# A change to a kernel

A Trainium2 kernel in raw Bass. Each change is traced through the code before it is run; then its result is given, and at the end why.

## The inputs

From the reference program:

~~~python
D_MODEL = 1024
BATCH = 1
SEQ = 512
DEPTH = 1
CHUNK = 64
N_MIXERS = 2
N_GDN_LAYERS = (DEPTH + N_MIXERS - 1) // N_MIXERS
N_SB_LAYERS = DEPTH // N_MIXERS
GDN_HEAD_DIM = 128
GDN_QK_HEADS = D_MODEL // GDN_HEAD_DIM
GDN_V_HEADS = 2 * GDN_QK_HEADS
GDN_KEY_DIM = GDN_QK_HEADS * GDN_HEAD_DIM
GDN_VAL_DIM = GDN_V_HEADS * GDN_HEAD_DIM
GDN_CONV_DIM = 2 * GDN_KEY_DIM + GDN_VAL_DIM
GDN_IN_DIM = GDN_CONV_DIM + GDN_VAL_DIM + 2 * GDN_V_HEADS
CONV_WIDTH = 4
SB_HEAD_DIM = 64
SB_HEADS = D_MODEL // SB_HEAD_DIM
Q_BLOCK = 128
FFN_HIDDEN = -(-(8 * D_MODEL) // (3 * 256)) * 256
EPS = 1e-6
kernel_name = "hybrid_gdn_stickbreaking_trunk"
_drawn_inputs = setup_inputs
def setup_inputs(seed: int = 0) -> dict:
    key = jax.random.key(seed)
    ks = jax.random.split(key, 20)
    nrm = jax.random.normal
    f32 = jnp.float32
    x = nrm(ks[0], (BATCH, SEQ, D_MODEL), f32)
    gdn_w_in = nrm(ks[1], (N_GDN_LAYERS, D_MODEL, GDN_IN_DIM), f32) * D_MODEL ** -0.5
    gdn_conv_w = nrm(ks[2], (N_GDN_LAYERS, GDN_CONV_DIM, CONV_WIDTH), f32) * CONV_WIDTH ** -0.5
    gdn_a_log = jnp.log(jax.random.uniform(ks[3], (N_GDN_LAYERS, GDN_V_HEADS), f32, 1.0, 16.0))
    dt = jnp.exp(jax.random.uniform(ks[4], (N_GDN_LAYERS, GDN_V_HEADS), f32,
                                    math.log(1e-3), math.log(1e-1)))
    gdn_dt_bias = dt + jnp.log(-jnp.expm1(-dt))
    gdn_norm_w = 1.0 + 0.02 * nrm(ks[5], (N_GDN_LAYERS, GDN_HEAD_DIM), f32)
    gdn_w_out = nrm(ks[6], (N_GDN_LAYERS, GDN_VAL_DIM, D_MODEL), f32) * GDN_VAL_DIM ** -0.5
    sb_w_qkv = nrm(ks[7], (N_SB_LAYERS, D_MODEL, 3 * D_MODEL), f32) * D_MODEL ** -0.5
    sb_w_o = nrm(ks[8], (N_SB_LAYERS, D_MODEL, D_MODEL), f32) * D_MODEL ** -0.5
    mix_norm_w = 1.0 + 0.02 * nrm(ks[9], (DEPTH, D_MODEL), f32)
    ffn_norm_w = 1.0 + 0.02 * nrm(ks[10], (DEPTH, D_MODEL), f32)
    ffn_w_gate = nrm(ks[11], (DEPTH, D_MODEL, FFN_HIDDEN), f32) * D_MODEL ** -0.5
    ffn_w_up = nrm(ks[12], (DEPTH, D_MODEL, FFN_HIDDEN), f32) * D_MODEL ** -0.5
    ffn_w_down = nrm(ks[13], (DEPTH, FFN_HIDDEN, D_MODEL), f32) * FFN_HIDDEN ** -0.5
    final_norm_w = 1.0 + 0.02 * nrm(ks[14], (D_MODEL,), f32)
    return {"x": x, "gdn_w_in": gdn_w_in, "gdn_conv_w": gdn_conv_w, "gdn_a_log": gdn_a_log,
            "gdn_dt_bias": gdn_dt_bias, "gdn_norm_w": gdn_norm_w, "gdn_w_out": gdn_w_out,
            "sb_w_qkv": sb_w_qkv, "sb_w_o": sb_w_o, "mix_norm_w": mix_norm_w,
            "ffn_norm_w": ffn_norm_w, "ffn_w_gate": ffn_w_gate, "ffn_w_up": ffn_w_up,
            "ffn_w_down": ffn_w_down, "final_norm_w": final_norm_w}
def setup_inputs(seed=0):
    import zlib
    import numpy as np
    out = dict(_drawn_inputs(seed))
    spreads = {}
    factors = {'gdn_norm_w': 4.45, 'mix_norm_w': 2.993, 'ffn_norm_w': 4.415, 'final_norm_w': 2.871}
    for name, (base, spread) in spreads.items():
        noise = np.random.default_rng([zlib.crc32(name.encode()), seed]).standard_normal(out[name].shape)
        drawn = base * np.exp(spread * noise) if base else spread * noise
        out[name] = __import__('jax').numpy.asarray(drawn.astype(out[name].dtype))
    for name, factor in factors.items():
        out[name] = (out[name] * factor).astype(out[name].dtype)
    return out
~~~

## The kernel

This version passes the check below. Parts that the changes do not touch are left out, as marked.

~~~python
from contextlib import ExitStack
import numpy as np
import concourse.bass as bass
from concourse import mybir
F32 = mybir.dt.float32
F32R = mybir.dt.float32r
ALU = mybir.AluOpType
ACT = mybir.ActivationFunctionType
P = 128
D = 1024
T = 512
NT = T // P
KD = D // P
HEADS = 16
GROUPS = HEADS // 2
CONV = 4
PADC = CONV - 1
FFN = 2816
KF = FFN // P
EPS = 1e-6
# ... lines 21 to 23 left out
LEVELS = (2, 3, 4, 5, 6, 7)
IDENT, TWO_IDENT, INCL, STRICT, PAIR = range(5)
LEVEL0 = 5
NCONST = LEVEL0 + len(LEVELS)
K_G, K_GC, K_NEG_EGC, K_DEC, K_EGL, K_BETA = range(6)
HALF = 4
RING = 4
SLOT_K = 6
UNITS_GROUP = 12
U_OUT = GROUPS * UNITS_GROUP
U_FFN = U_OUT + 4 * KD
# ... lines 35 to 56 stand in the diff
NLE_SET = "natural_log_exp_and_others"
def shape_constants():
    i = np.arange(P)
# ... lines 60 to 68 left out
def build(nc, x, w_in, conv_w, a_log, dt_bias, norm_w, w_out, mix_w, ffn_w, w_gate, w_up, w_down,
          fin_w, consts, out):
    with ExitStack() as ctx:
        def sem(name):
            return ctx.enter_context(nc.semaphore(name))
# ... lines 74 to 82 left out
        cst = sb("cst", [P, NCONST, P])
        ones = sb("ones", [P, P])
        cw = sb("cw", [P, GROUPS, 4, CONV])
# ... lines 86 to 100 left out
        raw = sb("raw", [P, 4, PADC + T])
        kq = sb("kq", [P, NT, 2, P])
        va_at = place[0]
        va = sb("va", [P, 2, T])
# ... lines 105 to 107 left out
        amat = sb("amat", [P, 2, NT, P])
# ... lines 109 to 111 left out
        dmat = sb("dmat", [P, 2, NT, P])
        xmat = sb("xmat", [P, 2, NT, P], F32R, at=d_at)
        emat = sb("emat", [P, 2, NT, P], at=d_at)
        dcmat = sb("dcmat", [P, 2, NT, P])
        ymat = sb("ymat", [P, 2, NT, P], F32R)
        p_at = place[0]
        pmat = sb("pmat", [P, 2, NT, P], F32R)
        yfin = sb("yfin", [P, 2, NT, P], at=p_at)
        rstd = sb("rstd", [P, 2, T], at=p_at)
        qhat = sb("qhat", [P, 2, NT, P])
        attn = sb("attn", [P, 2, NT, P])
        kdec = sb("kdec", [P, 2, NT, P])
        qk, ktok = attn[:, 1, :, :], kdec[:, 1, :, :]
        qsq = sb("qsq", [P, T])
        ksq = sb("ksq", [P, T])
# ... lines 127 to 130 left out
        gg = sb("gg", [P, 6, 2, NT])
        cwg = sb("cwg", [P, 4, CONV])
        s1 = sb("s1", [P, NT])
        rc = sb("rc", [P, NT])
        nk = sb("nk", [P, NT])
        cc = sb("cc", [P, 2, NT])
# ... lines 137 to 144 left out
        ss = sb("ss", [P, NT], at=work + 32768)
# ... lines 146 to 176 left out
        bank = [ctx.enter_context(nc.psum_tensor(f"bank{i}", [P, T], F32)) for i in range(8)]
        b4 = [b[:, :].rearrange("p (t i) -> p t i", i=P) for b in bank]
        ident = cst[:, IDENT, :]
        def over_tiles(table):
            return cst[:, table, :].unsqueeze(1).to_broadcast([P, NT, P])
        def per_token(col, n=NT):
            return col.unsqueeze(2).to_broadcast([P, n, P])
# ... lines 184 to 198 left out
        units_used = sem("units_used")
# ... lines 200 to 220 left out
        bc_done = sem("bc_done")
        ssq_done = sem("ssq_done")
        kk_done = sem("kk_done")
        kt_done = sem("kt_done")
# ... lines 225 to 231 stand in the diff
        z_done = sem("z_done")
        o_done = sem("o_done")
        sn_done = sem("sn_done")
        oss_done = sem("oss_done")
        evac_done = sem("evac_done")
        egrow_done = sem("egrow_done")
        dexp_done = sem("dexp_done")
        silu_done = sem("silu_done")
        vsilu_done = sem("vsilu_done")
        zsilu_done = sem("zsilu_done")
        sq_done = sem("sq_done")
        qk_copied = sem("qk_copied")
        ktok_copied = sem("ktok_copied")
        nkln_done = sem("nkln_done")
# ... lines 246 to 252 stand in the diff
        oln_done = sem("oln_done")
# ... lines 254 to 260 stand in the diff
        vconv_step = sem("vconv_step")
        vconv_done = sem("vconv_done")
        s1_done = sem("s1_done")
        c_chain = sem("c_chain")
# ... lines 265 to 270 stand in the diff
        y1_done = sem("y1_done")
        vn_done = sem("vn_done")
        pm_done = sem("pm_done")
# ... lines 274 to 276 left out
        osum_done = sem("osum_done")
        of_made = sem("of_made")
        fin_done = sem("fin_done")
# ... lines 280 to 309 left out
        nl = len(LEVELS)
# ... lines 311 to 379 left out
        def _(pool):
# ... lines 381 to 390 left out
            def group(g, first):
                for u in range(6):
# ... lines 393 to 396 left out
                    for hf in range(2):
                        m = 2 * u + hf
                        n = g * UNITS_GROUP + m
                        src = wraw[u // 2][:, HALF * hf:HALF * hf + HALF, (u % 2) * P:(u % 2 + 1) * P]
# ... lines 401 to 418 left out
            def pair(n0, half):
                for m in range(8):
                    up, f, hf = (m // 2) % 2, m // 4, m % 2
# ... lines 422 to 432 left out
        def _(pe):
# ... lines 434 to 459 left out
            def project(g, n, start=False):
                u, k, m = n // KD, n % KD, n // HALF
                if k == 0:
                    if u < 2 and not start:
                        pe.wait_ge(zsilu_done, g * 2 - (1 - u))
                    elif u == 1:
                        pe.wait_ge(bat_copied, 1)
                    elif u >= 2:
                        pe.wait_ge(evac_done, g * 4 + (u - 1))
                if k % HALF == 0:
                    pe.wait_ge(lo_ready, g * UNITS_GROUP + (m + 1))
                for j, (w, r) in enumerate(((wlo, h_hi), (whi, h_lo), (whi, h_hi))):
                    mm = nc.tensor.matmul(bank[6 + u % 2][:, :], w[m % RING][:, k % HALF, :], r[:, k, :],
                                          start=(k == 0 and j == 0), stop=(k == KD - 1 and j == 2))
                if k % HALF == HALF - 1:
                    mm.then_inc(units_used, 1)
            def out_slice(m):
# ... lines 477 to 483 left out
                for j, (w, r) in enumerate(((wlo, o_hi), (whi, o_lo), (whi, o_hi))):
# ... lines 485 to 488 left out
            for n in range(KD):
                project(0, n, True)
            pe.wait_ge(bat_copied, 1)
            for t in range(NT):
                mm = nc.tensor.transpose(b4[4][:, t, :], bat[:, t * P:(t + 1) * P], ident)
            mm.then_inc(ba_turned, 1)
            for k in range(KD):
# ... lines 496 to 498 left out
                for t in range(NT):
                    mm = nc.tensor.transpose(b4[k % 4][:, t, :], xs[:, t, k * P:(k + 1) * P], ident)
                mm.then_inc(xt_in_bank, 1)
                if k >= 2:
                    project(0, KD + k - 2, True)
            for n in range(KD + 6, 2 * KD):
                project(0, n, True)
            pe.wait_ge(ones_set, 1)
            pe.wait_ge(const_in, 16)
            pe.wait_ge(gate_dve, 6)
            gall = gates[:, K_G, :, :].rearrange("p h t -> p (h t)")
# ... lines 510 to 517 stand in the diff
                def fill(step):
                    for _ in range(plan[step]):
                        n = issued[0]
                        if n < Z_SLICES:
                            project(g, QKV_SLICES + n)
                        elif last and n < Z_SLICES + 48:
                            out_slice(n - Z_SLICES)
# ... lines 525 to 586 stand in the diff
                    mm.then_inc(res_done, 1)
                for a in range(2):
                    pe.wait_ge(vsilu_done, g * 2 + a + 1)
                    for t in range(NT):
                        mm = nc.tensor.transpose(b4[2 + a][:, t, :], va[:, a, t * P:(t + 1) * P], ident)
# ... lines 592 to 597 stand in the diff
                                              start=True, stop=True)
                    mm.then_inc(yf_done, 1)
                for t in range(NT):
                    if t > 0:
                        pe.wait_ge(s_done, g * 6 + 2 * t)
                        nc.tensor.matmul(bank[0][:, 0:2 * P], kq[:, t, 0, :],
                                         state[:, :, :].rearrange("p a i -> p (a i)"),
                                         start=True, stop=True).then_inc(ks_done, 1)
                    fill(f"z{t}")
# ... lines 607 to 617 left out
                    fill(f"s{t}")
                    if t > 0:
                        for a in range(2):
                            nc.tensor.matmul(b4[4 + a][:, t, :], state[:, a, :], qhat[:, a, t, :],
# ... lines 622 to 631 left out
                    if t == 0:
                        pe.wait_ge(qhat_done, g * 2 + 2)
                        pe.wait_ge(attn_done, g * 2 + 2)
                    for a in range(2):
# ... lines 636 to 643 stand in the diff
                fill("end")
            with pe.Fori(0, GROUPS - 1) as g:
                delta_rule(g, False)
            delta_rule(GROUPS - 1, True)
            def square_sum(c):
                pe.wait_ge(x1sq_done, c + 1)
                nc.tensor.matmul(bank[5][:, :], ones[:, :], sq[:, c % 4, :],
# ... lines 651 to 666 left out
            def ffn_tile(n0, up, f, par, free, first_pass=False):
                if free:
                    pe.wait_ge(prod_done if up else gs_done, f - 1)
                for hf in range(2):
                    pe.wait_ge(lo_ready, n0 + (hf + 1))
# ... lines 672 to 704 left out
            def finish_tile(c, s):
# ... lines 706 to 711 left out
                for t in range(NT):
                    dst = bank[t][:, (c % 4) * P:(c % 4 + 1) * P]
# ... lines 714 to 725 left out
        def _(act):
# ... lines 727 to 746 left out
            nc.scalar.activation(rs[:, :], rs[:, :], ACT.Exp, scale=-0.5).then_inc(rs_ready, 1)
            act.wait_ge(vec_in_bank, 1)
            nc.scalar.copy(vcol[:, :], bank[7][:, 0:3 * KD + 1]).then_inc(vec_done, 1)
            act.wait_ge(ba_in, 16)
            nc.scalar.copy(ba_hi[:, :, :], ba_raw[:, :, :]).then_inc(ba_hi_ready, 1)
            act.wait_ge(vec_done, 1)
            for k in range(KD):
                act.wait_ge(h_in_bank, k + 1)
                nc.scalar.activation(h_hi[:, k, :], bank[k % 4][:, :], ACT.Copy, scale=mixw[:, k:k + 1]).then_inc(h_hi_ready, 1)
            act.wait_ge(small_in, 96)
            nc.scalar.activation(ealog[:, :], alog[:, :], ACT.Exp).then_inc(gate_act, 1)
            act.wait_ge(ba_in_bank, 1)
            nc.scalar.copy(bat[:, :], bank[7][:, :]).then_inc(bat_copied, 1)
            act.wait_ge(ba_turned, 1)
            nc.scalar.activation(bt[:, :, :], b4[4][:, :, P - 32:P - 16], ACT.Exp, scale=-1.0).then_inc(gate_act, 1)
            act.wait_ge(gate_dve, 2)
            nc.scalar.activation(ab[:, :, :], ab[:, :, :], ACT.Exp, scale=-1.0).then_inc(gate_act, 1)
            act.wait_ge(gate_act, 3)
            nc.scalar.activation(ab[:, :, :], ab[:, :, :], ACT.Ln, bias=biases[:, B_ONE:B_ONE + 1]).then_inc(gate_act, 1)
            for k in range(KD):
                act.wait_ge(xt_in_bank, k + 1)
                nc.scalar.copy(xt[:, k, :], bank[k % 4][:, :]).then_inc(xt_copied, 1)
            def evac(g, u):
                act.wait_ge(units_used, g * UNITS_GROUP + 2 * (u + 1))
                nc.scalar.copy(raw[:, u, PADC:PADC + T], bank[6 + u % 2][:, :]).then_inc(evac_done, 1)
            act.wait_ge(sums_in_bank, 1)
            flat = [gates[:, k, :, :].rearrange("p h t -> p (h t)") for k in range(6)]
            nc.scalar.activation(flat[K_NEG_EGC], bank[5][:, 0:HEADS * NT], ACT.Exp).then_inc(gate_act, 1)
            nc.scalar.activation(flat[K_EGL], bank[5][:, HEADS * NT:2 * HEADS * NT], ACT.Exp).then_inc(gate_act, 1)
# ... lines 776 to 783 stand in the diff
                act.wait_ge(units_used, n - (RING - 1))
                nc.scalar.copy(whi[slot][:, 0:src.shape[1], :], src).then_inc(hi_ready, 1)
            def round_out(p):
                tile, src, loads = out_source(p)
                round_unit(U_OUT + p, p % RING, src, wo_in[tile % 4], loads)
            def round_o(k):
                act.wait_ge(fin_done, k + 1)
                nc.scalar.copy(o_hi[:, k, :], ost[:, k, :]).then_inc(o_hi_ready, 1)
            def delta_rule(g, last):
                plan = FILL_LAST if last else FILL
                taken = [0]
                def evac_before(step):
                    done = min(slices_before(plan, step), Z_SLICES if last else 48) // KD
                    while taken[0] < done:
                        u = taken[0]
                        if u < 2:
                            act.wait_ge(units_used, g * UNITS_GROUP + 2 * (u + 5))
                            nc.scalar.activation(sz[:, u, :], bank[6 + u][:, :], ACT.Silu).then_inc(zsilu_done, 1)
# ... lines 802 to 828 stand in the diff
                    nc.scalar.copy(amat_r[:, a, :, :], amat[:, a, :, :]).then_inc(ar_done, 1)
# ... lines 830 to 836 stand in the diff
                        for p in EXTRA_ROUND[lv][0]:
                            round_out(p)
# ... lines 839 to 841 left out
                            round_o(k)
                    if i == V_SILU_LEVEL:
# ... lines 844 to 857 stand in the diff
                    evac_before("f")
                    act.wait_ge(yf_done, g * 2 + a + 1)
                    nc.scalar.copy(yfin[:, a, :, :], b4[4 + a][:, :, :]).then_inc(yf_copied, 1)
                for t in range(NT):
                    evac_before(f"z{t}")
                    act.wait_ge(z_done, g * NT + t + 1)
# ... lines 864 to 875 stand in the diff
                                         scale=1.0 / P).then_inc(oln_done, 1)
                for a in range(2):
                    act.wait_ge(oln_done, g * 2 + a + 1)
                    nc.scalar.activation(rstd[:, a, :], rstd[:, a, :], ACT.Exp, scale=-0.5).then_inc(rstd_done, 1)
                evac_before("end")
            with act.Fori(0, GROUPS - 1) as g:
                delta_rule(g, False)
            delta_rule(GROUPS - 1, True)
# ... lines 884 to 888 left out
            def round_ffn(n0, half, m, first=False, loads=None):
                up, f, hf = (m // 2) % 2, m // 4, m % 2
                need = loads if m in (0, 2) else None
                round_unit(n0 + m, m % RING, wraw[2 * half + up][:, HALF * hf:HALF * hf + HALF, f * P:(f + 1) * P],
                           wf_in[2 * half + up] if need is not None else None, need)
            def take_x1(c):
# ... lines 895 to 897 left out
                nc.scalar.activation(sq[:, c % 4, :], xt[:, c, :], ACT.Square).then_inc(x1sq_done, 1)
                nc.scalar.activation(h2_hi[:, c, :], xt[:, c, :], ACT.Copy, scale=ffnw[:, c:c + 1]).then_inc(h2_hi_ready, 1)
# ... lines 900 to 963 left out
        def _(dve):
# ... lines 965 to 968 left out
            for k in range(KD):
                dve.wait_ge(h_hi_ready, k + 1)
                nc.vector.scalar_tensor_tensor(out=h_lo[:, k, :], in0=bank[k % 4][:, :], scalar=mixw[:, k:k + 1],
                                               in1=h_hi[:, k, :].bitcast(F32), op0=ALU.mult,
                                               op1=ALU.subtract).then_inc(h_lo_ready, 1)
            dve.wait_ge(small_in, 96)
            dve.wait_ge(gate_act, 2)
            nc.vector.tensor_tensor(yt[:, :, :], b4[4][:, :, P - 16:P], dtb[:, :].unsqueeze(1).to_broadcast([P, NT, HEADS]),
                                    ALU.add).then_inc(gate_dve, 1)
            dve.wait_ge(gate_dve, 1)
            nc.vector.scalar_tensor_tensor(out=ab[:, :, :], in0=yt[:, :, :], scalar=-1.0, in1=yt[:, :, :],
                                           op0=ALU.mult, op1=ALU.max).then_inc(gate_dve, 1)
            nc.vector.tensor_scalar(bt[:, :, :], bt[:, :, :], 1.0, None, ALU.add).then_inc(gate_dve, 1)
# ... lines 982 to 986 left out
            nc.vector.scalar_tensor_tensor(out=sp_[:, :, :], in0=yt[:, :, :], scalar=0.0, in1=ab[:, :, :],
                                           op0=ALU.max, op1=ALU.add).then_inc(gate_dve, 1)
            dve.wait_ge(gate_dve, 5)
            nc.vector.scalar_tensor_tensor(out=by_head[K_G], in0=sp_[:, :, :], scalar=-1.0,
                                           in1=ealog[:, :].unsqueeze(1).to_broadcast([P, NT, HEADS]),
                                           op0=ALU.mult, op1=ALU.mult).then_inc(gate_dve, 1)
            dve.wait_ge(gate_act, 6)
            nc.vector.tensor_copy(flat[K_GC], bank[5][:, 0:HEADS * NT]).then_inc(gate_dve, 1)
            nc.vector.tensor_scalar(flat[K_NEG_EGC], flat[K_NEG_EGC], -1.0, None, ALU.mult).then_inc(gate_dve, 1)
            dve.wait_ge(gate_dve, 7)
            nc.vector.tensor_tensor(gl_gc[:, :], bank[5][:, HEADS * NT:2 * HEADS * NT], flat[K_GC],
                                    ALU.subtract).then_inc(gate_dve, 1)
            dve.wait_ge(gate_act, 7)
# ... lines 1000 to 1035 stand in the diff
                nc.vector.tensor_tensor(cc[:, :, :], gg[:, K_BETA, :, :], rc[:, :].unsqueeze(1).to_broadcast([P, 2, NT]),
# ... lines 1037 to 1071 stand in the diff
                        for a in range(2):
# ... lines 1073 to 1084 stand in the diff
                        nc.vector.tensor_tensor(pmat[:, a, :, :], b4[a][:, :, :], over_tiles(LEVEL0 + i), ALU.mult).then_inc(pm_done, 1)
                    between_levels(i)
                for a in range(2):
                    dve.wait_ge(res_done, g * 2 + a + 1)
                    nc.vector.scalar_tensor_tensor(out=emat[:, a, :, :], in0=b4[a][:, :, :], scalar=-1.0, in1=over_tiles(TWO_IDENT),
                                                   op0=ALU.mult, op1=ALU.add).then_inc(e_done, 1)
                dve.wait_ge(nk_done, g + 1)
                for a in range(2):
                    dve.wait_ge(vt_done, g * 2 + 2)
                    nc.vector.tensor_tensor(vn[:, a, :, :], b4[2 + a][:, :, :], per_token(nk[:, :]), ALU.mult).then_inc(vn_done, 1)
                for t in range(NT):
                    if t > 0:
                        dve.wait_ge(ks_done, g * 3 + t)
                        for a in range(2):
# ... lines 1099 to 1104 stand in the diff
                            new = bank[2][:, a * P:(a + 1) * P]
                            if t == 0:
                                nc.vector.tensor_copy(state[:, a, :], new).then_inc(s_done, 1)
                            else:
# ... lines 1109 to 1121 stand in the diff
                                                   op0=ALU.mult, op1=ALU.mult).then_inc(of_made, 1)
                for a in range(2):
                    dve.wait_ge(of_made, g * 2 + a + 1)
                    dve.wait_ge(zsilu_done, g * 2 + a + 1)
                    nc.vector.tensor_tensor(ost[:, bass.ds(g * 2 + a, 1), :].squeeze(1), rstd[:, a, :], sz[:, a, :],
                                            ALU.mult).then_inc(fin_done, 1)
            with dve.Fori(0, GROUPS - 1) as g:
                delta_rule(g, False)
            delta_rule(GROUPS - 1, True)
            for c in range(KD):
                dve.wait_ge(units_used, U_OUT + 13 + c if c < 4 else U_OUT + 4 * (c + 1))
                nc.vector.tensor_tensor(xt[:, c, :], bank[OUT_BANK[c]][:, :], xt[:, c, :], ALU.add).then_inc(x1_done, 1)
                dve.wait_ge(h2_hi_ready, c + 1)
                nc.vector.scalar_tensor_tensor(out=h2_lo[:, c, :], in0=xt[:, c, :], scalar=ffnw[:, c:c + 1],
                                               in1=h2_hi[:, c, :].bitcast(F32), op0=ALU.mult,
                                               op1=ALU.subtract).then_inc(h2_lo_ready, 1)
            dve.wait_ge(rstd2_done, 1)
            def ffn_pair(f0, n0):
                for f in range(2):
                    dve.wait_ge(units_used, n0 + (4 * f + 2))
                    nc.vector.tensor_tensor(tmp[:, f, :], bank[f][:, :], rstd2[:, :], ALU.mult).then_inc(gs_done, 1)
                    dve.wait_ge(units_used, n0 + (4 * f + 4))
                    dve.wait_ge(sg_done, f0 + (f + 1))
                    nc.vector.tensor_tensor(tmp[:, f, :], bank[2 + f][:, :], tmp[:, f, :], ALU.mult).then_inc(prod_done, 1)
                    dve.wait_ge(prod_done, f0 + (f + 1))
                    nc.vector.tensor_tensor(tmp[:, f, :], tmp[:, f, :], rstd2[:, :], ALU.mult).then_inc(prod2_done, 1)
                    dve.wait_ge(act_hi_ready, f0 + (f + 1))
                    at = bass.ds(f0 + f, 1)
                    nc.vector.tensor_tensor(act_lo[:, at, :].squeeze(1), tmp[:, f, :], act_hi[:, at, :].squeeze(1).bitcast(F32),
                                            ALU.subtract).then_inc(act_lo_ready, 1)
# ... lines 1152 to 1178 left out
~~~

## The check

Each version is built for the chip and then run in the instruction-level simulator with its race detector on. The run must end, and the outputs must be finite and agree with the reference within bounds. A version can fail by a data race, a semaphore race, a deadlock, NaN or inf, wrong values, a read of memory that it has not written, or a refusal by the build. The simulator fills memory that was never written with NaN and refuses most reads of bytes that still belong to an earlier tile. The race detector takes semaphore waits and drains, with what follows from them, as order. Queue order serves between TensorE's matmuls and transposes, except in the row-tile case below; on another engine it does not order a compute instruction's write after an earlier compute instruction's read, whatever the distance. It also counts as data races, when nothing orders them, two engines on one PSUM bank and 32-partition quadrant, reads included; two matmuls from different row tiles of one tiling mode into one bank and quadrant; and two Pool instructions in which different Q7 cores both read or both write the same 16 partitions, the cores being counted from each operand's start partition. A wait on an engine's compute instruction covers its earlier compute instructions. Most reads of SBUF or PSUM bytes last written under another tensor's name are refused, padding included.

## Change 1, to the kernel above

~~~diff
--- before.py
+++ after.py
@@ -35,22 +35,21 @@
 U_DOWN = U_FFN + 4 * KF
 DOWN_K = (6, 6, 5, 5)
 Z_SLICES, QKV_SLICES = 16, 32
-FILL = {"ssq": 14, "kk": 1, "y0": 4, "y1": 1}
+FILL = {"kk": 10, "y0": 3, "y1": 2}
 for _l in LEVELS:
     FILL[f"p{_l}"] = 1
     FILL[f"x{_l}"] = 1
-FILL.update({"r": 1, "f": 1})
+FILL.update({"r": 2, "f": 3})
 for _t in range(NT):
     FILL[f"z{_t}"] = 1
     FILL[f"s{_t}"] = 1
-FILL["ss"] = 3
-FILL["end"] = 48
-FILL_LAST = {"ssq": 14, "kk": 1, "y0": 1, "y1": 0, "p2": 0, "x2": 0, "p3": 0, "x3": 1}
+FILL.update({"kn": 3, "ss": 2, "end": 48})
+FILL_LAST = {"kk": 15, "y0": 1, "y1": 0, "p2": 0, "x2": 0, "p3": 0, "x3": 1}
 for _l in LEVELS[2:]:
     FILL_LAST[f"p{_l}"] = 2
     FILL_LAST[f"x{_l}"] = 2
 FILL_LAST.update({"r": 1, "f": 1, "z0": 1, "s0": 1, "z1": 1, "s1": 1, "z2": 1, "s2": 0, "z3": 0, "s3": 0,
-                  "ss": 3, "end": 21})
+                  "kn": 0, "ss": 3, "end": 21})
 EXTRA_ROUND = {2: ((0,), (0, 1)), 3: ((1,), (2, 3)), 4: ((2,), (4, 5)), 5: ((), (6, 7, 8, 9)),
                6: ((3,), (10, 11)), 7: ((4,), (12, 13))}
 V_SILU_LEVEL = 4
@@ -225,7 +224,8 @@
         vt_done = sem("vt_done")
         xt1_done = sem("xt1_done")
         p_done = sem("p_done")
-        xy_done = sem("xy_done")
+        xp_done = sem("xp_done")
+        yp_done = sem("yp_done")
         res_done = sem("res_done")
         yf_done = sem("yf_done")
         ks_done = sem("ks_done")
@@ -246,7 +246,8 @@
         nk_done = sem("nk_done")
         ar_done = sem("ar_done")
         x1_copied = sem("x1_copied")
-        xy_copied = sem("xy_copied")
+        x_copied = sem("x_copied")
+        y_copied = sem("y_copied")
         yf_copied = sem("yf_copied")
         z_copied = sem("z_copied")
         osq_done = sem("osq_done")
@@ -254,7 +255,6 @@
         rstd_done = sem("rstd_done")
         gg_done = sem("gg_done")
         cwg_done = sem("cwg_done")
-        arg_made = sem("arg_made")
         arg_done = sem("arg_done")
         conv_step = sem("conv_step")
         conv_done = sem("conv_done")
@@ -265,6 +265,7 @@
         qhat_done = sem("qhat_done")
         kdec_done = sem("kdec_done")
         dc_done = sem("dc_done")
+        dg_done = sem("dg_done")
         attn_done = sem("attn_done")
         a_chain = sem("a_chain")
         a_done = sem("a_done")
@@ -510,8 +511,25 @@
             nc.tensor.matmul(bank[5][:, 0:HEADS * NT], cst[:, INCL, :], gall, start=True, stop=True)
             nc.tensor.matmul(bank[5][:, HEADS * NT:2 * HEADS * NT], ones[:, :], gall,
                              start=True, stop=True).then_inc(sums_in_bank, 1)
-            for n in range(2 * KD, QKV_SLICES):
+            def gc_rows(g):
+                pe.wait_ge(gg_done, g + 1)
+                for a in range(2):
+                    for t in range(NT):
+                        mm = nc.tensor.matmul(b4[a][:, t, :], gg[:, K_G, a, t:t + 1].to_broadcast([P, P]),
+                                              cst[:, INCL, :], start=True, stop=True)
+                    mm.then_inc(bc_done, 1)
+            def key_norms(g):
+                pe.wait_ge(sq_done, g * 2 + 1)
+                for t in range(NT):
+                    mm = nc.tensor.matmul(bank[3][:, t:t + 1], ksq[:, t * P:(t + 1) * P], ones[:, 0:1],
+                                          start=True, stop=True)
+                mm.then_inc(ssq_done, 1)
+            for n in range(2 * KD, 3 * KD):
                 project(0, n)
+            gc_rows(0)
+            for n in range(3 * KD, QKV_SLICES):
+                project(0, n)
+            key_norms(0)
             def delta_rule(g, last):
                 plan = FILL_LAST if last else FILL
                 issued = [0]
@@ -525,62 +543,55 @@
                         elif n < Z_SLICES + QKV_SLICES:
                             project(g + 1, n - Z_SLICES)
                         issued[0] += 1
-                pe.wait_ge(gg_done, g + 1)
-                for a in range(2):
-                    for t in range(NT):
-                        mm = nc.tensor.matmul(b4[a][:, t, :], gg[:, K_G, a, t:t + 1].to_broadcast([P, P]),
-                                              cst[:, INCL, :], start=True, stop=True)
-                    mm.then_inc(bc_done, 1)
-                fill("ssq")
-                pe.wait_ge(sq_done, g * 2 + 1)
-                for t in range(NT):
-                    mm = nc.tensor.matmul(bank[5][:, t:t + 1], ksq[:, t * P:(t + 1) * P], ones[:, 0:1],
-                                          start=True, stop=True)
-                mm.then_inc(ssq_done, 1)
                 fill("kk")
                 pe.wait_ge(sq_done, g * 2 + 2)
+                pe.wait_ge(egrow_done, g * 2 + 2)
                 for t in range(NT):
-                    mm = nc.tensor.matmul(bank[2 + t // 2][:, (t % 2) * 256:(t % 2) * 256 + 256],
+                    mm = nc.tensor.matmul(bank[t // 2][:, (t % 2) * 256:(t % 2) * 256 + 256],
                                           kq[:, t, 0, :], kq[:, t, :, :].rearrange("p a i -> p (a i)"),
                                           start=True, stop=True)
                 mm.then_inc(kk_done, 1)
+                for a in range(2):
+                    fill(f"y{a}")
+                    pe.wait_ge(y1_done, g * 2 + a + 1)
+                    for t in range(NT):
+                        mm = nc.tensor.transpose(b4[2 + a][:, t, :], ymat[:, a, t, :].bitcast(F32), ident)
+                    mm.then_inc(xt1_done, 1)
                 for t in range(NT):
                     mm = nc.tensor.transpose(b4[4][:, t, :], kq[:, t, 0, :], ident)
                 mm.then_inc(kt_done, 1)
-                for a in range(2):
-                    fill(f"y{a}")
-                    pe.wait_ge(y1_done, g * 2 + a + 1)
-                    for t in range(NT):
-                        mm = nc.tensor.transpose(b4[a][:, t, :], ymat[:, a, t, :].bitcast(F32), ident)
-                    mm.then_inc(xt1_done, 1)
                 for i, lv in enumerate(LEVELS):
                     fill(f"p{lv}")
                     for a in range(2):
                         if i == 0:
+                            pe.wait_ge(qk_copied, g * 2 + 2)
                             pe.wait_ge(ar_done, g * 2 + a + 1)
                             pe.wait_ge(x1_copied, g * 2 + a + 1)
                         else:
-                            pe.wait_ge(xy_copied, g * (2 * nl) + 2 * (i - 1) + a + 1)
+                            pe.wait_ge(x_copied, g * (2 * nl) + 2 * (i - 1) + a + 1)
                         for t in range(NT):
                             mm = nc.tensor.matmul(b4[a][:, t, :], amat_r[:, a, t, :], xmat[:, a, t, :],
                                                   start=True, stop=True)
                         mm.then_inc(p_done, 1)
                     fill(f"x{lv}")
                     for a in range(2):
-                        if i == 0:
-                            pe.wait_ge(qk_copied, g * 2 + 2)
-                            pe.wait_ge(ktok_copied, g + 1)
+                        if i > 0:
+                            pe.wait_ge(y_copied, g * (2 * nl) + 2 * (i - 1) + a + 1)
                         pe.wait_ge(pm_done, g * (2 * nl) + 2 * i + a + 1)
                         for t in range(NT):
-                            nc.tensor.matmul(b4[2 + a][:, t, :], ymat[:, a, t, :], pmat[:, a, t, :],
-                                             start=True, stop=True)
+                            mm = nc.tensor.matmul(b4[2 + a][:, t, :], ymat[:, a, t, :], pmat[:, a, t, :],
+                                                  start=True, stop=True)
+                        mm.then_inc(xp_done, 1)
+                    if i == 0:
+                        pe.wait_ge(ktok_copied, g + 1)
+                    for a in range(2):
                         for t in range(NT):
                             mm = nc.tensor.matmul(b4[4 + a][:, t, :], pmat[:, a, t, :], ymat[:, a, t, :],
                                                   start=True, stop=True)
-                        mm.then_inc(xy_done, 1)
+                        mm.then_inc(yp_done, 1)
                 fill("r")
                 for a in range(2):
-                    pe.wait_ge(xy_copied, g * (2 * nl) + 2 * (nl - 1) + a + 1)
+                    pe.wait_ge(x_copied, g * (2 * nl) + 2 * (nl - 1) + a + 1)
                     for t in range(NT):
                         mm = nc.tensor.matmul(b4[a][:, t, :], amat[:, a, t, :], xmat[:, a, t, :].bitcast(F32),
                                               start=True, stop=True)
@@ -592,6 +603,7 @@
                     mm.then_inc(vt_done, 1)
                 fill("f")
                 for a in range(2):
+                    pe.wait_ge(y_copied, g * (2 * nl) + 2 * (nl - 1) + a + 1)
                     pe.wait_ge(e_done, g * 2 + a + 1)
                     for t in range(NT):
                         mm = nc.tensor.matmul(b4[4 + a][:, t, :], emat[:, a, t, :], ymat[:, a, t, :].bitcast(F32),
@@ -636,8 +648,15 @@
                         mm = nc.tensor.matmul(b4[4 + a][:, t, :], zbuf[:, a, :], attn[:, a, t, :],
                                               start=(t == 0), stop=True)
                 mm.then_inc(o_done, 1)
+                if not last:
+                    gc_rows(g + 1)
+                fill("kn")
+                if not last:
+                    key_norms(g + 1)
                 fill("ss")
                 for a in range(2):
+                    if a == 1 and not last:
+                        pe.wait_ge(s1_done, g + 2)
                     pe.wait_ge(osum_done, g * 2 + a + 1)
                     nc.tensor.matmul(bank[2 + a][:, :], ones[:, :], osq[:, a, :],
                                      start=True, stop=True).then_inc(oss_done, 1)
@@ -776,8 +795,32 @@
             act.wait_ge(gate_dve, 9)
             nc.scalar.activation(flat[K_DEC], gl_gc[:, :], ACT.Exp).then_inc(gate_act, 1)
             act.wait_ge(pad_set, 1)
-            for u in range(4):
-                evac(0, u)
+            evac(0, 0)
+            evac(0, 1)
+            def silu_and_square(g, n, squares):
+                act.wait_ge(conv_done, g * 2 + n + 1)
+                nc.scalar.activation(kq[:, :, n, :], dcmat[:, n, :, :], ACT.Silu).then_inc(silu_done, 1)
+                act.wait_ge(silu_done, g * 2 + n + 1)
+                nc.scalar.activation(squares[:, :].rearrange("p (t i) -> p t i", i=P), kq[:, :, n, :],
+                                     ACT.Square).then_inc(sq_done, 1)
+            def decay(g):
+                for a in range(2):
+                    act.wait_ge(arg_done, g * 2 + a + 1)
+                    nc.scalar.activation(qhat[:, a, :, :], b4[a][:, :, :], ACT.Exp).then_inc(egrow_done, 1)
+                for a in range(2):
+                    nc.scalar.activation(dmat[:, a, :, :], dmat[:, a, :, :], ACT.Exp).then_inc(dexp_done, 1)
+            def key_length(g):
+                act.wait_ge(s1_done, g + 1)
+                nc.scalar.activation(nk[:, :], s1[:, :], ACT.Ln).then_inc(nkln_done, 1)
+                act.wait_ge(nkln_done, g + 1)
+                nc.scalar.activation(nk[:, :], nk[:, :], ACT.Exp, scale=0.5).then_inc(nk_done, 1)
+            evac(0, 2)
+            silu_and_square(0, 0, ksq)
+            silu_and_square(0, 1, qsq)
+            evac(0, 3)
+            act.preload_act_table_set(NLE_SET)
+            decay(0)
+            key_length(0)
             def round_unit(n, slot, src, loaded=None, loads=None):
                 if loaded is not None:
                     act.wait_ge(loaded, loads)
@@ -802,27 +845,12 @@
                         else:
                             evac(g + 1, u - 2)
                         taken[0] += 1
-                for a in range(2):
-                    act.wait_ge(bc_done, g * 2 + a + 1)
-                    nc.scalar.activation(qhat[:, a, :, :], b4[a][:, :, :], ACT.Exp).then_inc(egrow_done, 1)
-                for a in range(2):
-                    act.wait_ge(arg_done, g * 2 + a + 1)
-                    nc.scalar.activation(dmat[:, a, :, :], dmat[:, a, :, :], ACT.Exp).then_inc(dexp_done, 1)
-                for n in range(2):
-                    act.wait_ge(conv_done, g * 2 + n + 1)
-                    nc.scalar.activation(kq[:, :, n, :], kq[:, :, n, :], ACT.Silu).then_inc(silu_done, 1)
-                for n, dst in enumerate((ksq, qsq)):
-                    act.wait_ge(silu_done, g * 2 + n + 1)
-                    nc.scalar.activation(dst[:, :].rearrange("p (t i) -> p t i", i=P), kq[:, :, n, :],
-                                         ACT.Square).then_inc(sq_done, 1)
-                evac_before("ssq")
+                evac_before("kk")
                 act.wait_ge(kk_done, g + 1)
                 for hf in range(2):
-                    pairs = bank[2 + hf][:, :].rearrange("p (t a i) -> p t a i", a=2, i=P)
-                    act.wait_ge(a_chain, g * 6 + 4)
+                    pairs = bank[hf][:, :].rearrange("p (t a i) -> p t a i", a=2, i=P)
+                    act.wait_ge(a_chain, g * 4 + 4)
                     nc.scalar.copy(qk[:, 2 * hf:2 * hf + 2, :], pairs[:, :, 1, :]).then_inc(qk_copied, 1)
-                act.wait_ge(kt_done, g + 1)
-                nc.scalar.copy(ktok[:, :, :], b4[4][:, :, :]).then_inc(ktok_copied, 1)
                 evac_before("y0")
                 for a in range(2):
                     act.wait_ge(a_done, g * 2 + a + 1)
@@ -830,7 +858,9 @@
                 evac_before("y1")
                 for a in range(2):
                     act.wait_ge(xt1_done, g * 2 + a + 1)
-                    nc.scalar.copy(xmat[:, a, :, :], b4[a][:, :, :]).then_inc(x1_copied, 1)
+                    nc.scalar.copy(xmat[:, a, :, :], b4[2 + a][:, :, :]).then_inc(x1_copied, 1)
+                act.wait_ge(kt_done, g + 1)
+                nc.scalar.copy(ktok[:, :, :], b4[4][:, :, :]).then_inc(ktok_copied, 1)
                 for i, lv in enumerate(LEVELS):
                     evac_before(f"x{lv}")
                     if last:
@@ -844,14 +874,12 @@
                         for a in range(2):
                             act.wait_ge(vconv_done, g * 2 + a + 1)
                             nc.scalar.activation(va[:, a, :], va[:, a, :], ACT.Silu).then_inc(vsilu_done, 1)
-                        act.preload_act_table_set(NLE_SET)
-                        nc.scalar.activation(nk[:, :], s1[:, :], ACT.Ln).then_inc(nkln_done, 1)
-                        act.wait_ge(nkln_done, g + 1)
-                        nc.scalar.activation(nk[:, :], nk[:, :], ACT.Exp, scale=0.5).then_inc(nk_done, 1)
                     for a in range(2):
-                        act.wait_ge(xy_done, g * (2 * nl) + 2 * i + a + 1)
-                        nc.scalar.copy(xmat[:, a, :, :], b4[2 + a][:, :, :])
-                        nc.scalar.copy(ymat[:, a, :, :], b4[4 + a][:, :, :]).then_inc(xy_copied, 1)
+                        act.wait_ge(xp_done, g * (2 * nl) + 2 * i + a + 1)
+                        nc.scalar.copy(xmat[:, a, :, :], b4[2 + a][:, :, :]).then_inc(x_copied, 1)
+                    for a in range(2):
+                        act.wait_ge(yp_done, g * (2 * nl) + 2 * i + a + 1)
+                        nc.scalar.copy(ymat[:, a, :, :], b4[4 + a][:, :, :]).then_inc(y_copied, 1)
                 if last:
                     round_out(5)
                 for a in range(2):
@@ -864,12 +892,22 @@
                     nc.scalar.copy(zbuf[:, :, :].rearrange("p a i -> p (a i)"), bank[1][:, 0:2 * P]).then_inc(z_copied, 1)
                     if last and t < 3:
                         round_out(6 + t)
+                if not last:
+                    silu_and_square(g + 1, 0, ksq)
                 act.wait_ge(o_done, g + 1)
                 for a in range(2):
                     nc.scalar.activation(osq[:, a, :], bank[4 + a][:, :], ACT.Square).then_inc(osq_done, 1)
+                evac_before("kn")
                 if last:
                     round_out(9)
+                else:
+                    act.wait_ge(osum_done, g * 2 + 2)
+                    silu_and_square(g + 1, 1, qsq)
                 evac_before("ss")
+                act.preload_act_table_set(NLE_SET)
+                if not last:
+                    decay(g + 1)
+                    key_length(g + 1)
                 for a in range(2):
                     act.wait_ge(oss_done, g * 2 + a + 1)
                     nc.scalar.activation(rstd[:, a, :], bank[2 + a][:, :], ACT.Ln, bias=biases[:, B_QEPS:B_QEPS + 1],
@@ -1000,36 +1038,39 @@
             dve.wait_ge(xt_copied, KD)
             nc.vector.memset(raw[:, :, 0:PADC], 0.0).then_inc(pad_set, 1)
             dve.wait_ge(gate_dve, 9)
+            def take_taps(g):
+                nc.vector.tensor_copy(cwg[:, :, :], cw[:, bass.ds(g, 1), :, :].squeeze(1)).then_inc(cwg_done, 1)
+                dve.wait_ge(cwg_done, g + 1)
             def take_scalars(g):
                 nc.vector.tensor_copy(gg[:, :, :, :], gates[:, :, bass.ds(g * 2, 2), :]).then_inc(gg_done, 1)
-                nc.vector.tensor_copy(cwg[:, :, :], cw[:, bass.ds(g, 1), :, :].squeeze(1)).then_inc(cwg_done, 1)
-            take_scalars(0)
-            def delta_rule(g, last):
                 dve.wait_ge(gg_done, g + 1)
-                for a in range(2):
-                    dve.wait_ge(egrow_done, g * 2 + a + 1)
-                    nc.vector.tensor_tensor(dmat[:, a, :, :], b4[a][:, :, :], per_token(gg[:, K_GC, a, :]),
-                                            ALU.subtract).then_inc(arg_made, 1)
-                for a in range(2):
-                    dve.wait_ge(arg_made, g * 2 + a + 1)
-                    nc.vector.tensor_scalar(dmat[:, a, :, :], dmat[:, a, :, :], 0.0, None, ALU.min).then_inc(arg_done, 1)
-                dve.wait_ge(cwg_done, g + 1)
-                def convolve(j, tiles, accs, step, done):
-                    for n, (u, acc) in enumerate(zip(tiles, accs)):
-                        src = raw[:, u, j:j + T].rearrange("p (t i) -> p t i", i=P)
-                        if j == CONV - 1:
-                            dve.wait_ge(evac_done, g * 4 + (u + 1))
-                            nc.vector.tensor_scalar(acc, src, cwg[:, u, j:j + 1], None, ALU.mult).then_inc(step, 1)
-                        else:
-                            dve.wait_ge(step, g * 6 + 2 * (CONV - 2 - j) + n + 1)
-                            nc.vector.scalar_tensor_tensor(out=acc, in0=src, scalar=cwg[:, u, j:j + 1], in1=acc,
-                                                           op0=ALU.mult, op1=ALU.add).then_inc(done if j == 0 else step, 1)
-                kq_acc = (kq[:, :, 0, :], kq[:, :, 1, :])
-                v_acc = tuple(va[:, a, :].rearrange("p (t i) -> p t i", i=P) for a in range(2))
-                for j in range(CONV - 1, -1, -1):
-                    convolve(j, (1, 0), kq_acc, conv_step, conv_done)
+            def convolve(g, j, n, tiles, accs, step, done):
+                u, acc = tiles[n], accs[n]
+                src = raw[:, u, j:j + T].rearrange("p (t i) -> p t i", i=P)
+                if j == CONV - 1:
+                    dve.wait_ge(evac_done, g * 4 + (u + 1))
+                    nc.vector.tensor_scalar(acc, src, cwg[:, u, j:j + 1], None, ALU.mult).then_inc(step, 1)
+                else:
+                    dve.wait_ge(step, g * 6 + 2 * (CONV - 2 - j) + n + 1)
+                    nc.vector.scalar_tensor_tensor(out=acc, in0=src, scalar=cwg[:, u, j:j + 1], in1=acc,
+                                                   op0=ALU.mult, op1=ALU.add).then_inc(done if j == 0 else step, 1)
+            kq_acc = (dcmat[:, 0, :, :], dcmat[:, 1, :, :])
+            v_acc = tuple(va[:, a, :].rearrange("p (t i) -> p t i", i=P) for a in range(2))
+            def convolve_kq(g, j, n):
+                convolve(g, j, n, (1, 0), kq_acc, conv_step, conv_done)
+            def convolve_v(g, j):
+                for n in range(2):
+                    convolve(g, j, n, (2, 3), v_acc, vconv_step, vconv_done)
+            def exponents(g):
+                for a in range(2):
+                    dve.wait_ge(bc_done, g * 2 + a + 1)
+                    for t in range(NT):
+                        op = nc.vector.tensor_scalar(dmat[:, a, t, :], b4[a][:, t, :], gg[:, K_GC, a, t:t + 1], 0.0,
+                                                     ALU.subtract, ALU.min)
+                    op.then_inc(arg_done, 1)
+            def column_factors(g):
                 dve.wait_ge(ssq_done, g + 1)
-                nc.vector.tensor_scalar(s1[:, :], bank[5][:, 0:NT], EPS, None, ALU.add).then_inc(s1_done, 1)
+                nc.vector.tensor_scalar(s1[:, :], bank[3][:, 0:NT], EPS, None, ALU.add).then_inc(s1_done, 1)
                 dve.wait_ge(s1_done, g + 1)
                 nc.vector.reciprocal(rc[:, :], s1[:, :]).then_inc(c_chain, 1)
                 dve.wait_ge(c_chain, g * 3 + 1)
@@ -1037,35 +1078,39 @@
                                         ALU.mult).then_inc(c_chain, 1)
                 dve.wait_ge(c_chain, g * 3 + 2)
                 nc.vector.tensor_tensor(cd[:, :, :], cc[:, :, :], gg[:, K_DEC, :, :], ALU.mult).then_inc(c_chain, 1)
+            def decay_times_c(g):
+                dve.wait_ge(silu_done, g * 2 + 2)
                 for a in range(2):
                     dve.wait_ge(dexp_done, g * 2 + a + 1)
                     for t in range(NT):
                         nc.vector.scalar_tensor_tensor(out=dcmat[:, a, t, :], in0=dmat[:, a, t, :], scalar=cc[:, a, t:t + 1],
-                                                       in1=cst[:, INCL, :], op0=ALU.mult, op1=ALU.mult).then_inc(dc_done, 1)
+                                                       in1=cst[:, STRICT, :], op0=ALU.mult, op1=ALU.mult).then_inc(dc_done, 1)
+            take_taps(0)
+            take_scalars(0)
+            for j in range(CONV - 1, -1, -1):
+                for n in range(2):
+                    convolve_kq(0, j, n)
+            exponents(0)
+            column_factors(0)
+            decay_times_c(0)
+            def delta_rule(g, last):
+                convolve_v(g, 3)
                 dve.wait_ge(kk_done, g + 1)
                 for a in range(2):
                     dve.wait_ge(dc_done, g * 8 + 4 * a + 4)
                     for hf in range(2):
-                        pairs = bank[2 + hf][:, :].rearrange("p (t a i) -> p t a i", a=2, i=P)
+                        pairs = bank[hf][:, :].rearrange("p (t a i) -> p t a i", a=2, i=P)
                         nc.vector.tensor_tensor(amat[:, a, 2 * hf:2 * hf + 2, :], pairs[:, :, 0, :],
                                                 dcmat[:, a, 2 * hf:2 * hf + 2, :], ALU.mult).then_inc(a_chain, 1)
                 for a in range(2):
-                    dve.wait_ge(a_chain, g * 6 + 2 * a + 2)
-                    nc.vector.tensor_tensor(amat[:, a, :, :], amat[:, a, :, :], over_tiles(STRICT), ALU.mult).then_inc(a_chain, 1)
-                for a in range(2):
-                    dve.wait_ge(a_chain, g * 6 + 5 + a)
+                    dve.wait_ge(a_chain, g * 4 + 2 * a + 2)
                     nc.vector.tensor_tensor(amat[:, a, :, :], amat[:, a, :, :], over_tiles(IDENT), ALU.add).then_inc(a_done, 1)
                 for a in range(2):
                     dve.wait_ge(a_done, g * 2 + a + 1)
                     nc.vector.tensor_tensor(ymat[:, a, :, :], amat[:, a, :, :], over_tiles(PAIR), ALU.mult).then_inc(y1_done, 1)
                 def between_levels(i):
-                    if i == 0:
-                        convolve(3, (2, 3), v_acc, vconv_step, vconv_done)
-                        convolve(2, (2, 3), v_acc, vconv_step, vconv_done)
-                    elif i == 1:
-                        convolve(1, (2, 3), v_acc, vconv_step, vconv_done)
-                    elif i == 2:
-                        convolve(0, (2, 3), v_acc, vconv_step, vconv_done)
+                    if i < 3:
+                        convolve_v(g, 2 - i)
                     elif i == 3:
                         dve.wait_ge(ktok_copied, g + 1)
                         dve.wait_ge(c_chain, g * 3 + 3)
@@ -1073,12 +1118,23 @@
                             nc.vector.tensor_tensor(kdec[:, a, :, :], ktok[:, :, :], per_token(cd[:, a, :]),
                                                     ALU.mult).then_inc(kdec_done, 1)
                     elif i == 4:
+                        dve.wait_ge(a_chain, g * 4 + 4)
+                        for a in range(2):
+                            for t in range(NT):
+                                nc.vector.scalar_tensor_tensor(out=dcmat[:, a, t, :], in0=ident, scalar=cc[:, a, t:t + 1],
+                                                               in1=dcmat[:, a, t, :], op0=ALU.mult,
+                                                               op1=ALU.add).then_inc(dg_done, 1)
                         dve.wait_ge(qk_copied, g * 2 + 2)
                         for a in range(2):
+                            dve.wait_ge(dg_done, g * 8 + 4 * a + 4)
                             nc.vector.tensor_tensor(attn[:, a, :, :], qk[:, :, :], dcmat[:, a, :, :], ALU.mult).then_inc(attn_done, 1)
                     elif i == 5:
                         for a in range(2):
                             nc.vector.tensor_tensor(qhat[:, a, :, :], qhat[:, a, :, :], kq[:, :, 1, :], ALU.mult).then_inc(qhat_done, 1)
+                        if not last:
+                            dve.wait_ge(vconv_done, g * 2 + 2)
+                            take_taps(g + 1)
+                            dve.wait_ge(attn_done, g * 2 + 2)
                 for i, lv in enumerate(LEVELS):
                     for a in range(2):
                         dve.wait_ge(p_done, g * (2 * nl) + 2 * i + a + 1)
@@ -1099,6 +1155,8 @@
                             nc.vector.scalar_tensor_tensor(out=rbuf[:, a, :], in0=bank[0][:, a * P:(a + 1) * P],
                                                            scalar=gg[:, K_NEG_EGC, a, t:t + 1], in1=vn[:, a, t, :],
                                                            op0=ALU.mult, op1=ALU.add).then_inc(r_done, 1)
+                    if not last:
+                        convolve_kq(g + 1, CONV - 1 - t, 0)
                     if t < NT - 1:
                         dve.wait_ge(sn_done, g * 3 + t + 1)
                         for a in range(2):
@@ -1109,13 +1167,19 @@
                                 nc.vector.scalar_tensor_tensor(out=state[:, a, :], in0=state[:, a, :],
                                                                scalar=gg[:, K_EGL, a, t:t + 1], in1=new,
                                                                op0=ALU.mult, op1=ALU.add).then_inc(s_done, 1)
+                    if not last:
+                        convolve_kq(g + 1, CONV - 1 - t, 1)
                 if not last:
                     dve.wait_ge(r_done, g * 6 + 6)
                     take_scalars(g + 1)
+                    exponents(g + 1)
                 for a in range(2):
                     dve.wait_ge(osq_done, g * 2 + a + 1)
                     nc.vector.scalar_tensor_tensor(out=osq[:, a, :], in0=qsq[:, :], scalar=EPS * P * P, in1=osq[:, a, :],
                                                    op0=ALU.mult, op1=ALU.add).then_inc(osum_done, 1)
+                if not last:
+                    column_factors(g + 1)
+                    decay_times_c(g + 1)
                 for a in range(2):
                     dve.wait_ge(rstd_done, g * 2 + a + 1)
                     nc.vector.scalar_tensor_tensor(out=rstd[:, a, :], in0=bank[4 + a][:, :], scalar=nw, in1=rstd[:, a, :],
~~~

### Trace

1. Hunks in order.
- FILL tables: "ssq" removed, "kk" 10 (15 in the last group), "kn" added. This moves project slices (banks 6, 7) and ACT's evacuations.
- Semaphores: xy_done and xy_copied are split into x and y halves, arg_made goes, dg_done comes.
- PE: gc_rows (banks 0, 1) and key_norms (bank 3, formerly 5) move to the prologue and the previous group's tail. kk moves to banks 0, 1, y1 transposes to banks 2, 3, and X and Y products are separated. oss a=1 waits s1_done.
- ACT: silu_and_square, decay and key_length become functions called one group ahead. The head of delta_rule is now `evac_before("kk")`.
- DVE: the k/q convolution accumulates in dcmat and runs during the scan. Exponents are fused. dcmat uses STRICT, with the diagonal added at level 4.

2. Fill counts. FILL gives kk 10, y0 13, y1 15, x2 17, p6 24, x6 25, x7 27, r 29, f 32, s3 40, kn 43, ss 45, end 48. The last plan gives 15, 16, 17 (x3), 33 (x7), 35, 40, 43, 64 = 16 + 48. slices_before itself is not printed. `evac_before("end")` must reach 48//8 = 6 units, since project u=5 waits `evac_done, g * 4 + 4`. Counting up to but excluding "end" gives 45, hence 5 units and no evac(g+1, 3), and the old table also sums to 45 before "end". The old first call `evac_before("ssq")` would likewise have done nothing. So the count includes the step's own fill.

3. Does the early convolution hang? At t=0 DVE waits evac_done (g+1)*4+2, which is evac(g+1, 1). PE issues slice 31 in fill("f"), and ACT evacuates at "f" (32//8 = 4 units) before the yfin copies. PE's u=1 wait on zsilu_done g*2+2 is met at ACT's x2 (17//8 = 2). No cycle there.

4. Tail order. DVE take_scalars(g+1) follows `r_done, g * 6 + 6`; gc_rows waits gg_done g+2; exponents wait bc_done; osum follows. ACT squares k, then osq, evac(g+1, 2), then q after osum_done. PE key_norms needs sq_done (g+1)*2+1, set before osq. column_factors needs ssq_done; key_length needs s1_done. The chain runs forward.

5. PSUM banks. gc_rows writes bank 0 after DVE's r reads (r_done precedes gg_done). ACT's bank 1 copy feeds zbuf; PE's wait on it is left out, and o needs it. decay reads bank a after arg_done. kk waits `egrow_done, g * 2 + 2`. First-level p waits qk_copied, and ACT's qk copy waits a_chain g*4+4 (2 + 2 per group). Key norms in bank 3 are read for s1 before oss a=1 by `pe.wait_ge(s1_done, g + 2)`. The X and Y banks are held by x_copied and y_copied, with ktok_copied guarding bank 4.

6. dcmat. Convolution writes follow `dve.wait_ge(attn_done, g * 2 + 2)`. decay_times_c overwrites only after silu_done g*2+2. With STRICT, the diagonal lacks cc; level 4 adds ident*cc, and the old diagonal was exp(0)*cc, so values agree. dg_done counts 8 per group, matching g*8+4a+4.

7. dmat shares bytes with xmat and emat. exponents(g+1) waits bc_done, which PE raises after its emat matmuls; every dmat byte is rewritten before ACT's exp. qhat is rewritten after arg_done, hence after o. kq half 0 is rewritten after z_done of t=3, which follows the last ks. qsq is rewritten after osum_done g*2+2. cwg is rewritten after vconv_done. raw 0 and 1 are rewritten after ACT's own conv_done waits, raw 2 and 3 after vconv_done. What shares va's bytes is in omitted lines.

8. Now the removed head of ACT's delta_rule. Formerly, before `evac_before("ssq")`, ACT waited on arg_done, then on `conv_done, g * 2 + n + 1` for the current group. Those are DVE instructions of group g, so the waits covered everything DVE did in group g-1. Now `evac_before("kk")` comes first. Which buffer does it write, and who still reads it?

9. For g=1, kk gives 10//8 = 1, so u=0: `act.wait_ge(units_used, g * UNITS_GROUP + 2 * (u + 5))`, that is units_used 22, then `nc.scalar.activation(sz[:, u, :], ..., ACT.Silu)` writes sz[:, 0, :]. DVE's last act in group 0 is `nc.vector.tensor_tensor(ost[...], rstd[:, a, :], sz[:, a, :], ALU.mult).then_inc(fin_done, 1)`, which reads sz[:, 0, :]. sz is one buffer with slots 0 and 1, reused every group.

10. Does units_used 22 imply that read is over? Units 21 and 22 are project(1, 32..39), issued in fill("kk") before any other PE wait of group 1. project's waits there are `evac_done, g * 4 + 3` (ACT) and lo_ready (Pool). The latest DVE facts PE holds are osum_done 2 and s1_done 2, both raised before fin. Could lo_ready carry it? Pool's group code is partly left out; its printed part splits weights, with nothing of fin or sz.

11. Does ACT itself hold a later DVE fact? Its tail waits are osum_done, arg_done, s1_done, oss_done and oln_done, then `evac_before("end")` on units_used. The fin multiply comes after DVE's wait on rstd_done, which ACT raises just before that. From there ACT goes on to evac(1, 3), the loop edge and the sz write, while DVE does two rstd multiplies and then the two sz reads. fin_done is waited on ACT only in round_o, from the last group's levels on. The loops are per engine, with no printed barrier.

12. Slot 1 is written at x2 (last group: y0), after kk_done, a_chain and so on, which DVE raises in group g after fin. Only slot 0 is exposed. The pattern repeats for every g from 1, and for the last group (15//8 = 1).

13. Remaining places: s1 and nk are guarded by nk_done and s1_done; cc, cd and gg by r_done. ACT's Silu and Ln sets alternate, with the preload before decay. Operands are legal: the fused tensor_scalar reads PSUM with one fp32 pointer and one immediate.

14. Weighing: one fault is found, a write after read on sz[:, 0, :] between ACT's next-group Silu and DVE's final multiply, left open by the removal of the conv_done waits ahead of the evacuation. The Trainium skill's architecture page says engines run in parallel and meet only through semaphores, and none connects these two accesses. The race detector is expected to report it whatever the timing, since no wait orders the pair. No deadlock or wrong value is met sooner. The residual doubt lies in the unseen slices_before and Pool lines. Forecast: a data race.

Verdict before the run: it fails with a data race (chance of passing: 12 in 100).

### Result

The version failed with a data race.

~~~text
RaceCondition: Single-core race (core 0)
WRITE(sz_78) without proper synchronization with prior op READ(sz_78) which is DVE instruction #145, but this WRITE is only synchronized with DVE instructions through #131.
Prior Instruction I-4754 : DVE TensorTensor out=[dt.float32@ost_106_set:R[DVE_tmp_4759][[8192, 128], [1, 512]]] in=[dt.float32@rstd_89_set:[[1024, 128], [1, 512]], dt.float32@sz_78_set:[[1024, 128], [1, 512]]] op=AluOpType.mult  update:S[fin_done]++1
Current Instruction I-3657 : ACT Activation wait:S[units_used]>=R[Activation_tmp_3654] out=[dt.float32@sz_78_set:[[1024, 128], [1, 512]]] in=[dt.float32@bank6_set:[[512, 128], [1, 512]], 0, 1, 0] func=ActivationFunctionType.Silu  update:S[zsilu_done]++1
~~~

## Trying a fix

Steps 8 to 12 found this: the READ, DVE #145 (I-4754), is the `fin_done` multiply; the WRITE, I-3657, is ACT's Silu, ordered only through DVE #131. The repair supplies a `fin_done` wait for the previous group, placed before both `sz` slots' writes.

~~~diff
--- before.py
+++ after.py
@@ -841,4 +841,5 @@
                         u = taken[0]
                         if u < 2:
+                            act.wait_ge(fin_done, g * 2)
                             act.wait_ge(units_used, g * UNITS_GROUP + 2 * (u + 5))
                             nc.scalar.activation(sz[:, u, :], bank[6 + u][:, :], ACT.Silu).then_inc(zsilu_done, 1)
~~~

Each group raises `fin_done` twice, so `g * 2` covers every earlier read of `sz` and is zero in group 0. DVE's final multiplies need only `rstd_done` and older ACT work, so no cycle arises. Group g's own `fin_done` increments follow its `zsilu_done`, hence the wait, so no semaphore race is expected. The remaining risk is a second race first exposed now, most likely through a buffer placed in left-out lines, such as one sharing bytes with `va`. Chance of passing: 84 in 100.

The patched version passed the check.

The run confirms that a `fin_done` wait ahead of the Silu clears the report, and the second race that the forecast feared did not appear; the patched version was not run on a chip. It cures the fault and keeps the change whole. It orders a little more than needed: slot 0 needs only the a=0 multiply, and slot 1 already follows `a_chain`. Given up is overlap of the slot 0 Silu with the a=1 multiply. No other place shows the slip.

## Why change 1 failed

The deciding rule is the check's: between ACT and DVE only semaphore waits and drains, with what follows from them, count as order. The Trainium skill's architecture page also calls unsynchronised concurrent access a real hazard. Before the change, ACT waited `arg_done` and `conv_done` of its own group, DVE increments that follow the multiply. On a chip PE must first project eight slices, which may let the read come first, but no wait ensures it; this was not run.

The trace in hindsight. The forecast was right. Steps 8 to 11 decided it. Of the details that are off, two are named here, neither of which changes a conclusion. Step 12 counts `kk_done` among the increments DVE raises, but PE raises it; `a_chain` is the DVE increment that guards slot 1. Step 11's list of ACT's tail waits omits the `conv_done` waits in `silu_and_square`, which DVE raises before the `s1` write.

Step 2 inferred that unprinted `slices_before` counts the step's own fill. The message supports that: without it, "kk" would bring no Silu, and the first one would follow the `a_chain` wait. Step 10 left unprinted Pool lines open; the message shows that they carried no order past the multiply. The patched version puts its wait before both slots, so its pass does not test step 12's view that slot 1 was already guarded. No second fault was named.

To carry over. When a change moves work into the previous iteration and its waits go with it, take each buffer that the engine writes next and check that a remaining wait or drain, or what follows from one, covers the other engine's last read of it in the previous trip.
